# A change to a kernel

A Trainium2 kernel in raw Bass. Each change is traced through the code before it is run; then its result is given, and at the end why.

## The inputs

From the reference program:

~~~python
D_MODEL = 1024
BATCH = 1
SEQ = 512
DEPTH = 1
N_HEADS = 8
QK_NOPE_DIM = 64
QK_ROPE_DIM = 32
V_HEAD_DIM = 64
Q_LORA_RANK = 256
KV_LORA_RANK = 128
ATTN_WIDTH = N_HEADS * V_HEAD_DIM
CONV_WIDTH = 512
CONV_K = 3
N_BRANCH = 2
BRANCH_WIDTH = 512
D_FF = 2816
N_SUB = 3
ROPE_THETA = 10000.0
Q_BLOCK = 128
EPS = 1e-6
IN_COLS = Q_LORA_RANK + KV_LORA_RANK + QK_ROPE_DIM + 3 * CONV_WIDTH + N_BRANCH * D_MODEL
GRID_W = 64
CTX_LEN = 256
D_FOURIER = 256
FOURIER_GROUPS = 4
D_CONV = 256
CONV_WIDTH_2 = 31
N_NA_HEADS = 8
NA_HEAD_DIM = 64
D_NA = N_NA_HEADS * NA_HEAD_DIM
WIN_ROWS = 8
WIN_COLS = 16
QKV_START = D_FOURIER + 2 * D_CONV
KV_START = QKV_START + D_NA
D_IN = QKV_START + 3 * D_NA
D_MIX = D_FOURIER + D_CONV + D_NA
D_FF_2 = 4 * D_MODEL
N_MOD = 6
RMS_EPS = 1e-6
LN_EPS = 1e-5
_drawn_inputs = setup_inputs
def setup_inputs(seed=0):
    out = dict(first_inputs(seed))
    for name, value in second_inputs(seed + 1).items():
        if name != "x":
            out[name + "_2"] = value
    return out
def setup_inputs(seed=0):
    import zlib
    import numpy as np
    out = dict(_drawn_inputs(seed))
    spreads = {}
    factors = {'b_ada': 2.979,
     'q_a_norm': 8.0,
     'kv_a_norm': 8.0,
     'q_norm_nope': 8.0,
     'k_norm_nope': 8.0,
     'q_norm_rope': 8.0,
     'k_norm_rope': 8.0,
     'norm1_g_2': 4.511,
     'conv_dw_b_2': 30.781,
     'conv_norm_g_2': 20.909,
     'conv_norm_b_2': 49.707,
     'conv_pw_b_2': 44.007,
     'na_rpb_2': 8.0,
     'norm2_g_2': 3.664}
    for name, (base, spread) in spreads.items():
        noise = np.random.default_rng([zlib.crc32(name.encode()), seed]).standard_normal(out[name].shape)
        drawn = base * np.exp(spread * noise) if base else spread * noise
        out[name] = __import__('jax').numpy.asarray(drawn.astype(out[name].dtype))
    for name, factor in factors.items():
        out[name] = (out[name] * factor).astype(out[name].dtype)
    return out
~~~

## The kernel

This version passes the check below. Parts that the changes do not touch are left out, as marked.

~~~python
import numpy as np
import concourse.bass as bass
from concourse import mybir
from contextlib import ExitStack, contextmanager
F32 = mybir.dt.float32
F32R = mybir.dt.float32r
I32 = mybir.dt.int32
ALU = mybir.AluOpType
ACT = mybir.ActivationFunctionType
AX = mybir.AxisListType
P = 128
D = 1024
KC = D // P
S = 512
TT = S // P
CTX = 256
FF = 2816
EPS, LN_EPS = 1e-6, 1e-5
H = 8
DN, DR, DV = 64, 32, 64
# ... lines 21 to 23 left out
COLS, ROWS = 64, 8
WIN = 16
# ... lines 26 to 35 left out
DH = 64
# ... lines 37 to 40 left out
RING = 4
LEAD = 3
# ... lines 43 to 51 left out
U_GATE = U_CONV + 12
U_BRANCH = U_GATE + 16
# ... lines 54 to 57 left out
U_OUT2 = U_IN2 + 18
# ... lines 59 to 68 left out
        self.sem, self.n, self.it, self.per, self.start = sem, 0, None, 0, 0
    def enter(self, it, per):
        self.it, self.per, self.start = it, per, self.n
    def leave(self, times):
        assert self.n == self.start + self.per, (self.sem, self.n, self.start, self.per)
        self.n, self.it = self.start + self.per * times, None
# ... lines 75 to 78 left out
def loop(eng, times, *tallies):
    if times == 1:
        yield 0
        return
    with eng.Fori(0, times) as it:
        for t, per in tallies:
            t.enter(it, per)
        yield it
        for t, per in tallies:
            t.leave(times)
def block_pair_kernel(nc, a, out):
    with ExitStack() as ctx:
# ... lines 91 to 100 left out
        X = sb("X", [P, KC * S])
        H_HI = sb("H_HI", [P, KC * S], F32R)
        H_LO = sb("H_LO", [P, KC * S], F32R)
# ... lines 104 to 107 left out
        A_HI = sb("A_HI", [P, KC * S], F32R)
        A_LO = sb("A_LO", [P, KC * S], F32R)
# ... lines 110 to 124 left out
        SQ = sb("SQ", [P, 2 * S])
        UN = sb("UN", [P, 2 * S])
        NRM = sb("NRM", [P, 4 * S], over=where["SQ"])
        RINV = sb("RINV", [P, S])
# ... lines 129 to 139 left out
        GATES = sb("GATES", [P, 2 * KC * S], over=scratch)
# ... lines 141 to 143 left out
        QTOK = sb("QTOK", [P, TT * H * DQ], over=scratch + 2 * KC * S * 4)
        KTOK = sb("KTOK", [P, TT * H * DQ], over=where["QTOK"] + TT * H * DQ * 4)
        KRF = sb("KRF", [P, S], over=where["QTOK"])
        V = sb("V", [P, TT * H * DV], over=where["QTOK"])
# ... lines 148 to 203 left out
        PT2 = sb("PT2", [P, 4 * S], over=where["H_LO"] + 4 * S * 4)
        assert where["PT2"] + 4 * S * 4 <= where["H_LO"] + KC * S * 4
        PROB2 = sb("PROB2", [P, 4 * S], over=where["SQ"])
# ... lines 207 to 216 left out
        bank = [ctx.enter_context(nc.psum_tensor(f"bank{i}", [P, S], F32)) for i in range(8)]
# ... lines 218 to 222 left out
        strip_done = sem("strip_done")
        bank_free = sem("bank_free")
# ... lines 225 to 258 left out
        dve_seq = sem("dve_seq")
# ... lines 260 to 279 left out
        neg_ready = sem("neg_ready")
        exp_done = sem("exp_done")
# ... lines 282 to 286 left out
        olo_ready = sem("olo_ready")
# ... lines 288 to 320 left out
        ft_act = sem("ft_act")
# ... lines 322 to 335 left out
        def chunk(t, k, n=S):
            return t[:, bass.ds(k * n, n)]
        def heads(t):
            return t.rearrange("p (h d) -> p h d", h=H)
        def soft_pair(p, i):
            return STAT[:, 160 + p % 2 * 6 + 2 * i:160 + p % 2 * 6 + 2 * i + 2]
# ... lines 342 to 407 left out
        def _(sp):
            def load_strip(u, slot, src):
                dst = strip_of(RAW, slot)[:, 0:src.shape[1] * src.shape[2]]
                sp.wait_ge(lo_ready, u + 1)
                sp.dma_start(dst.rearrange("p (k n) -> p k n", k=src.shape[1]), src).then_inc(raw_in[slot], 16)
            def load_gem(slot, src):
                dst = GBUF[:, slot * KC * GEM:(slot + 1) * KC * GEM].rearrange("p (k n) -> p k n", k=KC)
                sp.dma_start(dst, src).then_inc(gem_in[slot], 16)
# ... lines 416 to 422 left out
            def load_ffn(u, f, seq, w13, w2, src):
                for part, (c0, chunks) in enumerate(FFN_PARTS):
                    ups, tile_up, downs, tile_down = GEM_PLAN[f][part]
                    per = up_turn(ups, chunks)
                    def turn(it):
# ... lines 428 to 492 left out
            for part in (0, 2, 1):
                u = U_CONV + 4 * (0, 2, 1)[part]
                for m in range(4):
                    if part == 0 and m == 3:
                        sp.wait_ge(strip_done, U_LATENT + RING + RING)
                    load_strip(u + m, m, w_in[:, :, i3 + part * CW + m * P:i3 + part * CW + (m + 1) * P])
                if part == 0:
                    sp.wait_ge(strip_done, U_LATENT + RING)
# ... lines 501 to 510 left out
            for s, col in enumerate(IN2_COLS):
                load_strip(U_IN2 + s, (U_IN2 + s) % RING, w_in2[:, :, col:col + P])
                if s == 8:
                    sp.wait_ge(strip_done, U_IN2 + 1 + RING)
# ... lines 515 to 577 left out
        def _(pe):
            def wait_strip(u):
                pe.wait_ge(lo_ready, u + (1 + RING))
                pe.wait_ge(bank_free, u + 1)
            def products(dst, slot, blocks, hi, lo, n, cols=P, first=True, last=True):
                for i, (b, k) in enumerate(blocks):
                    w_hi = W_HI[:, slot * STRIP + b * cols:slot * STRIP + (b + 1) * cols]
                    w_lo = W_LO[:, slot * STRIP + b * cols:slot * STRIP + (b + 1) * cols]
                    x_hi, x_lo = hi[:, k * n:(k + 1) * n], lo[:, k * n:(k + 1) * n]
                    pe.matmul(dst, w_hi, x_hi, start=first and i == 0, stop=False)
                    pe.matmul(dst, w_hi, x_lo, start=False, stop=False)
                    mm = pe.matmul(dst, w_lo, x_hi, start=False, stop=last and i == len(blocks) - 1)
                return mm
            def strip(u, slot, hi, lo, chunks=KC, n=S, cols=P, each=None):
                wait_strip(u)
                for k in range(chunks):
                    if each is not None:
                        pe.wait_ge(each[0], each[1] + k + 1)
                    mm = products(bank[slot][0:cols, 0:n], slot, [(k, k)], hi, lo, n, cols,
                                  first=k == 0, last=k == chunks - 1)
                mm.then_inc(strip_done, 1)
            def strips(u0, count, hi, lo, chunks=KC, n=S, each=None):
                with loop(pe, count // RING) as it:
                    for j in range(RING):
                        strip(it * RING + (u0 + j), (u0 + j) % RING, hi, lo, chunks, n, each=each if j == 0 else None)
            def narrow_strip(u, slot, hi, lo):
# ... lines 604 to 610 left out
                mm.then_inc(strip_done, 1)
            def first_strips(u0, hi, lo, each):
# ... lines 613 to 615 left out
                for k in range(KC):
# ... lines 617 to 622 left out
                    for s, cut in zip(slots, at):
                        mm = pe.matmul(bank[s][:, :], W_HI[:, cut], chunk(lo, k), start=False, stop=k == KC - 1)
                        if k == KC - 1:
                            mm.then_inc(strip_done, 1)
            def begin(u0, hi, lo, each):
# ... lines 628 to 647 left out
                for s in range(RING):
                    products(bank[s][:, :], s, [(KC - 1, KC - 1)], hi, lo, S, first=False).then_inc(strip_done, 1)
            def new_strips(u0, count, hi, lo, each):
                first_strips(u0, hi, lo, each)
                strip(u0 + LEAD, (u0 + LEAD) % RING, hi, lo)
                strips(u0 + RING, count - RING, hi, lo)
# ... lines 654 to 656 left out
            pe.sem_inc(strip_done, RING)
            def keep_warm(count, b=7):
                for _ in range(count):
                    pe.matmul(bank[b][:, 0:P], IDENT[:, :], ONES[:, :], start=True, stop=True)
            def stat(b=4, warm=4):
# ... lines 662 to 664 left out
                keep_warm(warm)
# ... lines 666 to 669 left out
            def spread(warm=4):
                keep_warm(warm)
# ... lines 672 to 676 left out
                keep_warm(2 * warm)
            def fold(c0, c1, tiles):
                pe.wait_ge(gem_done, tiles)
                for r in range(4):
                    mm = pe.matmul(bank[5][32 * r:32 * r + 32, c0:c1], SUM32[:, :],
                                   FOLDED[:, 4 * c0 + r:4 * c1:4], start=True, stop=True)
# ... lines 683 to 687 left out
            def ffn(u, after_up, after_down):
                for i, (_, chunks) in enumerate(FFN_PARTS):
                    if u == U_FFN0:
                        begin(u, H_HI, H_LO, normed())
                        strips(u + RING, 2 * chunks - RING, H_HI, H_LO)
                    elif i == 0:
                        new_strips(u, 2 * chunks, H_HI, H_LO, normed())
                    else:
                        strips(u, 2 * chunks, H_HI, H_LO)
                    u += 2 * chunks
                    after_up[i]()
# ... lines 699 to 705 stand in the diff
                    if p < pairs:
                        scores(p, lambda i: pe.wait_ge(exp_done, n0 + 2 * p - 3 + i) if p >= 2 else None)
                    meanwhile(p)
                    if 0 <= p - 2 < pairs:
                        m = p - 2
                        for i in range(2):
                            pe.wait_ge(prob_ready, n0 + 2 * m + i + 1)
                            if m >= 1:
                                pe.wait_ge(pt_ready, n0 + 2 * m - 1 + i)
                            for k in range(keys(m)):
# ... lines 716 to 721 stand in the diff
                        pe.wait_ge(pt_ready, n0 + 2 * m + 2)
                        if c >= 2 and j == 0:
                            pe.wait_ge(olo_ready, c0 + c - 1)
                        for k in range(keys(m)):
                            for i in range(2):
                                at = (m % 2 * 2 + i) * S + k * P
# ... lines 728 to 736 stand in the diff
                first_strips(U_LATENT, H_HI, H_LO, normed())
                narrow_strip(U_LATENT + 3, (U_LATENT + 3) % RING, H_HI, H_LO)
                strips(U_CONV, 4, H_HI, H_LO)
                pe.wait_ge(lat_sq, 3)
                pe.matmul(bank[4][:, :], ONES[:, :], SQ[:, 0:S], start=True, stop=False)
# ... lines 742 to 747 left out
                strips(U_CONV + 4, 8, H_HI, H_LO)
# ... lines 749 to 765 left out
                strips(U_GATE, 2 * KC, H_HI, H_LO)
# ... lines 767 to 776 left out
                pe.wait_ge(bank_free, U_BRANCH + RING)
                def scores(p, free):
# ... lines 779 to 784 left out
                def make_values(step):
                    if step != 1:
                        return
                    for n in range(2 * H, 2 * H + TT):
                        t = n - 2 * H
                        pe.wait_ge((turn_act, turn_dve)[n % 2], n // 2 - 1)
                        pe.matmul(bank[4 + n % 4][:, :], CKVT[:, t * P:(t + 1) * P],
# ... lines 792 to 806 stand in the diff
                pe.wait_ge(ctx_ready, 2)
                for i, b in enumerate((4, 6, 7, 5)):
                    if b == 5:
                        pe.wait_ge(ctx_mod, 1)
                    for k in (2 * i, 2 * i + 1):
                        for t in range(2):
                            mm = pe.transpose(bank[b][:, k % 2 * CTX + t * P:k % 2 * CTX + (t + 1) * P],
                                              CTOK[:, t * D + k * P:t * D + (k + 1) * P], IDENT[:, :])
                    mm.then_inc(ctx_turned, 1)
            def mixer2():
                pe.wait_ge(clo_ready, KC)
                strips(U_CTX, 4, C_HI, C_LO, n=CTX)
                stat(warm=0)
                strip(U_CTX + 4, U_CTX % RING, C_HI, C_LO, n=CTX)
                spread(warm=0)
                for j in range(1, 4):
                    strip(U_CTX + 4 + j, (U_CTX + j) % RING, C_HI, C_LO, n=CTX)
# ... lines 824 to 845 left out
                pe.wait_ge(bank_free, U_OUT2 + RING)
# ... lines 847 to 850 left out
                for t in range(2):
                    pe.wait_ge((vw_act, vw_dve)[t], 3)
                    for c in range(4):
                        mm = pe.transpose(bank[4 + t][:, c * P:(c + 1) * P], VTC[:, c * CTX + t * P:c * CTX + (t + 1) * P],
# ... lines 855 to 887 left out
                                       start=t + c == 0, stop=t + c == TT)
                mm.then_inc(ln_sum, 1)
                over_tokens(1)
                turn_biases(range(6, H))
                pe.wait_ge(ln_inv, 1)
                for t in range(TT):
# ... lines 894 to 900 stand in the diff
                        pe.wait_ge(act_ready, 2)
                        for i, (w, x) in enumerate(((PW, ACC), (WF, FT))):
                            for m in range(2):
                                for c in range(2):
                                    mm = pe.matmul(bank[4 + 2 * i + m][:, :], w[:, (2 * c + m) * P:(2 * c + m + 1) * P], chunk(x, c),
                                                   start=c == 0, stop=c == 1)
                                mm.then_inc(mix_done, 1)
                        pe.wait_ge(mixed, 6)
                    if step == 3:
                        pe.wait_ge(mixed, 8)
# ... lines 911 to 917 stand in the diff
                            head = slice(DH * i, DH * i + DH)
                            if part:
# ... lines 920 to 934 stand in the diff
                for part in range(MLP_PARTS):
                    u = U_MLP + 2 * KC * part
                    if part == 0:
                        new_strips(u, KC, H_HI, H_LO, normed())
                    else:
                        strips(u, KC, H_HI, H_LO)
                    if part < MLP_PARTS - 1:
                        strips(u + KC, KC, A_HI, A_LO, each=widened(KC))
                        continue
                    strips(u + KC, RING, A_HI, A_LO, each=widened(KC))
                    for j in range(RING, KC):
                        strip(u + KC + j, (u + j) % RING, A_HI, A_LO)
# ... lines 947 to 1013 left out
        def _(act):
            def split_hi(u, slot, turn):
                act.wait_ge(raw_in[slot], turn * 16 + 16)
                act.wait_ge(strip_done, u + 1)
                act.activation(strip_of(W_HI, slot), strip_of(RAW, slot), ACT.Copy).then_inc(hi_ready, 1)
# ... lines 1019 to 1022 left out
            silu, ahi, un = Tally(silu_ready), Tally(ahi_ready), Tally(un_ready)
            std, nhi, hsum = Tally(stat_ready), Tally(nhi_ready), Tally(head_sum)
            def square(k, j):
                act.activation(SQ[:, j * S:(j + 1) * S], chunk(X, k), ACT.Square).then_inc(sq_ready, 1)
# ... lines 1027 to 1029 left out
            def norm(shift, between=None):
                for k in range(KC):
                    act.wait_ge(un_ready, un.add())
# ... lines 1033 to 1036 left out
            def ffn_up(u0, chunks):
                def turn(it, u0, c0, split=0):
                    for p in range(2):
# ... lines 1040 to 1043 left out
                        act.wait_ge(strip_done, it * RING + (g + 1 + RING))
                        act.activation(SG[:, p * S:(p + 1) * S], bank[g % RING][:, :], ACT.Silu).then_inc(silu_ready, 1)
                        act.wait_ge(bank_free, it * RING + (g + 2 + RING))
                        act.activation(chunk(A_HI, it * 2 + (c0 + p)), HF[:, p * S:(p + 1) * S], ACT.Copy).then_inc(ahi_ready, 1)
                if u0 == U_FFN0:
                    turn(0, u0, 0, split=1)
                    with loop(act, chunks // 2 - 1) as it:
                        turn(it, u0 + RING, 2)
                else:
                    with loop(act, chunks // 2) as it:
                        turn(it, u0, 0)
            def down(u0, squares=None):
# ... lines 1056 to 1065 left out
                with loop(act, KC // RING) as it:
                    for j in range(RING):
                        split_next(u0, it, j)
            def attend(turn, keys, prob, pt, output, meanwhile):
                pairs = TT * H // 2
                p0, n0 = turn * pairs, turn * 2 * pairs
                for p in range(pairs + 4):
                    if 0 <= p - 2 < pairs:
                        m = p - 2
                        if m >= 2:
                            act.wait_ge(pv_done, p0 + m - 1)
                        for i in range(2):
                            act.wait_ge(prob_turned, n0 + 2 * m + i + 1)
                            act.activation(chunk(pt, m % 2 * 2 + i)[:, 0:keys(m)], bank[4 + i][:, 0:keys(m)], ACT.Copy).then_inc(pt_ready, 1)
# ... lines 1080 to 1086 stand in the diff
                    if p >= 7 and (p - 3) % TT == 0:
                        c = (p - 3) // TT - 1
                        act.wait_ge(pv_done, p0 + (c + 1) * TT)
                        output(c, bank[6 + c % 2][:, :]).then_inc(ohi_ready, 1)
            def mixer1():
                token_rms()
# ... lines 1093 to 1103 left out
                act.activation(RINV[:, :], bank[5][:, :], ACT.Sqrt, bias=CONST[:, 0:1], scale=1.0 / KR).then_inc(lat_std, 1)
                with loop(act, 2) as it:
# ... lines 1106 to 1121 left out
                with loop(act, TT, (hsum, 1)) as t:
# ... lines 1123 to 1125 left out
                    for j in range(RING):
                        split_next(U_GATE, t, j)
                        act.wait_ge(strip_done, t * RING + (U_GATE + j + 1 + RING))
                        act.activation(chunk(GATES, t * RING + j), bank[(U_GATE + j) % RING][:, :],
# ... lines 1130 to 1139 left out
                def values():
                    for n in range(2 * H, 2 * H + TT, 2):
                        act.wait_ge(turned, n + 1)
                        act.activation(chunk(V, n - 2 * H), bank[4 + n % 4][:, :], ACT.Copy).then_inc(turn_act, 1)
# ... lines 1144 to 1151 left out
            def mixer2():
                act.wait_ge(gem_done, T_2)
                def context_strip(s):
                    split_next(U_CTX, 0, s)
                    act.wait_ge(strip_done, U_CTX + s + 1 + RING)
                    dst = KT2[:, s * KEYS + S:(s + 1) * KEYS] if s < 4 else chunk(VTC, s - 4, CTX)
                    act.activation(dst, bank[(U_CTX + s) % RING][:, 0:CTX], ACT.Copy).then_inc(bank_free, 1)
# ... lines 1159 to 1166 left out
                for s in range(len(IN2_COLS)):
# ... lines 1168 to 1170 left out
                    if s in (2, 4):
                        act.wait_ge(strip_done, u + 1 + RING)
# ... lines 1173 to 1176 left out
                    if s >= 6:
                        act.wait_ge(strip_done, u + 1 + RING)
                        part, c = (s - 6) // 4, (s - 6) % 4
# ... lines 1180 to 1213 left out
                act.activation(by_token(chunk(FT, 0)), by_residue(bank[0][:, :]), ACT.Copy).then_inc(ft_act, 1)
# ... lines 1215 to 1230 left out
            def mlp():
                token_rms()
                norm(M_2 + 3 * KC)
                for part in range(MLP_PARTS):
                    u = U_MLP + 2 * KC * part
                    with loop(act, KC // RING) as it:
                        for j in range(RING):
                            split_next(u, it, j)
                            act.wait_ge(strip_done, it * RING + (u + j + 1 + RING))
# ... lines 1240 to 1252 left out
            def copy_x(n):
                act.wait_ge(x_turned, n + 1)
                act.activation(chunk(X, X_ORDER[n]), bank[X_ORDER[n]][:, :], ACT.Copy).then_inc(x_act, 1)
# ... lines 1256 to 1281 left out
            for k in range(KC):
                act.wait_ge(un_ready, un.add())
# ... lines 1284 to 1295 left out
            for i, (_, chunks) in enumerate(FFN_PARTS):
# ... lines 1297 to 1308 left out
                if i == 1:
                    for k in range(KC):
                        act.wait_ge(ctx_full, k + 1)
                        act.activation(chunk(C_HI, k, CTX), chunk(HF, k % 4, CTX), ACT.Copy).then_inc(chi_ready, 1)
# ... lines 1313 to 1321 left out
        def _(dve):
            seq = Tally(dve_seq)
            def after(ins):
                ins.then_inc(dve_seq, 1)
                dve.wait_ge(dve_seq, seq.add())
# ... lines 1327 to 1345 left out
            def gem_tile(slot, vec, at):
                g = GBUF[:, slot * KC * GEM:(slot + 1) * KC * GEM]
                acc = GACC[:, 0:GEM], GACC[:, GEM:]
                for k in range(KC):
                    if k < 2:
                        ins = dve.tensor_scalar(acc[k], g[:, k * GEM:(k + 1) * GEM], CSIL[:, vec + k:vec + k + 1], None, ALU.mult)
                    else:
                        dve.wait_ge(dve_seq, seq.add(0) - 1)
# ... lines 1354 to 1356 left out
                    ins.then_inc(dve_seq, 1)
                    seq.add()
                dve.wait_ge(dve_seq, seq.add(0))
# ... lines 1360 to 1363 left out
            def gem_step(slot, seq_no, vec, at, also=None):
                dve.wait_ge(gem_in[slot], gem_of[slot].add(16))
# ... lines 1366 to 1369 left out
                gem_tile(slot, vec, at).then_inc(gem_done, 1)
# ... lines 1371 to 1383 left out
            def norm(factor, shift, between=None):
                dve.wait_ge(rinv_ready, rinv.add())
                start = h_own.n
                def normed(k):
                    if k >= 4:
                        dve.wait_ge(h_ready, start + k - 3)
                    dve.scalar_tensor_tensor(out=chunk(NRM, k % 4), in0=chunk(X, k), scalar=AMOD[:, factor + k:factor + k + 1],
                                             in1=bank[4][:, :], op0=ALU.mult, op1=ALU.mult).then_inc(un_ready, 1)
# ... lines 1392 to 1402 left out
            def ffn_up(u0, chunks, ups, seq_no, vec, tile, also):
# ... lines 1404 to 1406 left out
                def turn(it, skip=False):
                    for c in range(per):
# ... lines 1409 to 1413 left out
                        dve.wait_ge(strip_done, it * 2 * per + (g + 2 + RING))
                        dve.tensor_tensor(HF[:, p * S:(p + 1) * S], SG[:, p * S:(p + 1) * S], bank[(g + 1) % RING][:, :],
                                          ALU.mult).then_inc(bank_free, 2)
# ... lines 1417 to 1419 left out
                        dve.tensor_tensor(chunk(A_LO, it * per + c), HF[:, p * S:(p + 1) * S],
                                          chunk(A_HI, it * per + c).bitcast(F32), ALU.subtract).then_inc(alo_ready, 1)
                        if ups and c < GEM_RING:
                            gem_step(c, it * GEM_RING + (seq_no + c), vec, tile(it, c), also if c % 2 else None)
                if u0 == U_FFN0:
                    turn(0, skip=True)
                    for it in range(1, chunks // per):
                        turn(it)
                else:
                    with loop(dve, chunks // per, (silu, per), (ahi, per), (alo_own, per), *gem) as it:
                        turn(it)
            def down(u0, gate, gate0, seq_no=0, vec=None, tile=None, gem_at=()):
                def turn(it, strips):
                    for j in strips:
                        split_next(u0, it, j)
                        dve.wait_ge(strip_done, it * RING + (u0 + j + 1 + RING))
                        dve.scalar_tensor_tensor(out=chunk(X, it * RING + j), in0=bank[(u0 + j) % RING][:, :],
                                                 scalar=gate[:, bass.ds(it * RING + (gate0 + j), 1)],
                                                 in1=chunk(X, it * RING + j), op0=ALU.mult, op1=ALU.add).then_inc(bank_free, 1)
                        if u0 + KC == STRIPS:
                            dve.wait_ge(bank_free, u0 + j + 1 + RING)
                            dve.tensor_scalar(chunk(YT, j), chunk(X, j), COL1[:, V_FIN + j:V_FIN + j + 1], None,
                                              ALU.mult).then_inc(y_ready, 1)
# ... lines 1443 to 1445 left out
                if gem_at or u0 + KC == STRIPS:
                    turn(0, range(KC))
                else:
                    with loop(dve, KC // RING) as it:
                        turn(it, range(RING))
            def ffn(u, f, seq_no, vec, gate0, also, after_up, after_down):
                for part, (_, chunks) in enumerate(FFN_PARTS):
                    ups, tile_up, downs, tile_down = GEM_PLAN[f][part]
                    ffn_up(u, chunks, ups, seq_no, vec, tile_up, also)
                    after_up[part]()
                    u, seq_no = u + 2 * chunks, seq_no + ups
                    down(u, GHALF, gate0, seq_no, vec, tile_down, GEM_AFTER if downs else ())
                    after_down[part]()
                    u, seq_no = u + KC, seq_no + downs
            def attend(turn, keys, masked, prob, output, meanwhile):
# ... lines 1461 to 1467 stand in the diff
                    dve.tensor_scalar(probs, probs, soft_pair(m, 2)[:, i:i + 1], None, ALU.mult).then_inc(prob_ready, 1)
                for p in range(pairs + 4):
                    if turn == 0:
# ... lines 1471 to 1477 stand in the diff
                                after(dve.reciprocal(soft_pair(p - 1, 2)[:, i:i + 1], soft_pair(p - 1, 1)[:, i:i + 1]))
                                normalized(p - 1, i)
                    else:
# ... lines 1481 to 1487 stand in the diff
                                maximum(p, i)
                        if 0 <= p - 1 < pairs:
                            dve.wait_ge(exp_done, n0 + 2 * (p - 1) + 2)
                            after(dve.reciprocal(soft_pair(p - 1, 2), soft_pair(p - 1, 1)))
                            for i in range(2):
                                normalized(p - 1, i)
                    if p == 1:
                        meanwhile()
                    if p >= 7 and (p - 3) % TT == 0:
                        c = (p - 3) // TT - 1
                        dve.wait_ge(ohi_ready, c0 + c + 1)
                        output(c, bank[6 + c % 2][:, :]).then_inc(olo_ready, 1)
            def mixer1():
                token_factors()
                norm(A_1 + KC, 24)
                for j in range(4):
                    split_next(U_LATENT, 0, j)
                    dve.wait_ge(strip_done, U_LATENT + j + 1 + RING)
# ... lines 1506 to 1511 left out
                for j in range(4):
                    split_next(U_CONV, 0, j)
                    dve.wait_ge(strip_done, U_CONV + j + 1 + RING)
# ... lines 1515 to 1517 left out
                after(dve.reciprocal(RINV[:, :], RINV[:, :]))
                for k in range(2):
                    after(dve.scalar_tensor_tensor(out=chunk(CQT, k), in0=chunk(CQT, k), scalar=COL1[:, V_QA + k:V_QA + k + 1],
                                                   in1=UN[:, S:2 * S], op0=ALU.mult, op1=ALU.mult))
                after(dve.scalar_tensor_tensor(out=CKVT[:, :], in0=CKVT[:, :], scalar=COL1[:, V_KVA:V_KVA + 1],
                                               in1=RINV[:, :], op0=ALU.mult, op1=ALU.mult))
# ... lines 1524 to 1526 left out
                for j in range(4):
                    split_next(U_CONV + 4, 0, j)
                    dve.wait_ge(strip_done, U_CONV + 4 + j + 1 + RING)
                    ins = dve.tensor_tensor(ub[j][:, CK - 1:], bank[(U_CONV + j) % RING][:, :], chunk(XV, j), ALU.mult)
# ... lines 1531 to 1533 left out
                    after(dve.tensor_scalar(chunk(XV, j), ub[j][:, 0:S], taps[0], None, ALU.mult))
                    for t in range(1, CK):
                        after(dve.scalar_tensor_tensor(out=chunk(XV, j), in0=ub[j][:, t:t + S], scalar=taps[t],
                                                       in1=chunk(XV, j), op0=ALU.mult, op1=ALU.add))
# ... lines 1538 to 1555 left out
                for j in range(4):
                    split_next(U_CONV + 8, 0, j)
                    dve.wait_ge(strip_done, U_CONV + 8 + j + 1 + RING)
                    dve.tensor_tensor(chunk(XV, j), bank[(U_CONV + j) % RING][:, :], chunk(XV, j), ALU.mult).then_inc(bank_free, 1)
# ... lines 1560 to 1573 left out
                def scaled(x, inv, w):
                    after(dve.tensor_tensor(x, x, over_features(inv, x.shape[2]), ALU.mult))
                    after(dve.tensor_tensor(x, x, over_heads(w, x.shape[1]), ALU.mult))
                def rotated(x, t, tmp):
# ... lines 1578 to 1581 left out
                    dve.tensor_tensor(m[0], x1, cos, ALU.mult)
                    dve.tensor_tensor(m[1], x2, sin, ALU.mult)
                    dve.tensor_tensor(m[2], x2, cos, ALU.mult)
                    after(dve.tensor_tensor(m[3], x1, sin, ALU.mult))
                    dve.tensor_tensor(x1, m[0], m[1], ALU.subtract)
                    after(dve.tensor_tensor(x2, m[2], m[3], ALU.add))
                with loop(dve, TT, (seq, 14), (hsq, 3), (hstd, 2)) as t:
# ... lines 1589 to 1592 left out
                    dve.tensor_reduce(STAT[:, 0:H], heads(TQ0[:, :])[:, :, 0:DN], AX.X, ALU.add)
                    dve.tensor_reduce(STAT[:, H:2 * H], TQ1[:, 0:H * DN].rearrange("p (h d) -> p h d", h=H), AX.X, ALU.add)
                    dve.tensor_reduce(STAT[:, 2 * H:3 * H], heads(TQ0[:, :])[:, :, DN:], AX.X, ALU.add)
                    dve.tensor_reduce(STAT[:, 3 * H:3 * H + 1], TQ1[:, H * DN:H * DN + DR], AX.X, ALU.add).then_inc(head_sum, 1)
# ... lines 1597 to 1601 left out
                    rotated(q[:, :, DN:], t, RINV[:, :])
# ... lines 1603 to 1612 left out
                def values():
                    for n in range(2 * H + 1, 2 * H + TT, 2):
                        dve.wait_ge(turned, n + 1)
                        dve.tensor_copy(chunk(V, n - 2 * H), bank[4 + n % 4][:, :]).then_inc(turn_dve, 1)
                def masked(p, i, scores):
                    own = scores[:, p % TT * P:(p % TT + 1) * P]
                    return dve.tensor_tensor(own, own, CAUSAL[:, :], ALU.add)
                attend(0, lambda p: (p % TT + 1) * P, masked, PROB,
                       lambda c, src: dve.tensor_tensor(chunk(A_LO, c), src, chunk(A_HI, c).bitcast(F32), ALU.subtract), values)
                with loop(dve, KC // RING, (seq, 2 * RING)) as it:
                    for j in range(RING):
# ... lines 1624 to 1631 stand in the diff
                        dve.tensor_tensor(chunk(H_LO, it * RING + j), un, chunk(H_HI, it * RING + j).bitcast(F32),
                                          ALU.subtract).then_inc(mlo_ready, 1)
                down(U_OUT, MOD, 40)
            def mixer2():
                for s in range(4):
                    split_next(U_CTX, 0, s)
# ... lines 1638 to 1646 left out
                def convolve(count):
                    for c, t in taps[:count]:
                        tap, v = COL3[:, 2 * t + c:2 * t + c + 1], cv[c][:, t:t + S]
                        if t == 0:
                            ins = dve.tensor_scalar(chunk(ACC, c), v, tap, COL1[:, V_DWB + c:V_DWB + c + 1], ALU.mult, ALU.add)
                        else:
                            ins = dve.scalar_tensor_tensor(out=chunk(ACC, c), in0=v, scalar=tap, in1=chunk(ACC, c),
                                                           op0=ALU.mult, op1=ALU.add)
# ... lines 1655 to 1661 left out
                for s in range(len(IN2_COLS)):
                    u = U_IN2 + s
                    split_next(U_IN2, 0, s)
                    if s < 2:
                        dve.wait_ge(strip_done, u + 1 + RING)
# ... lines 1667 to 1676 left out
                    elif s in (3, 5):
                        c = s // 2 - 1
                        dve.wait_ge(strip_done, u + 1 + RING)
                        dve.wait_ge(sig_ready, c + 1)
                        ins = dve.tensor_tensor(cv[c][:, PAD2:PAD2 + S], bank[u % RING][:, :], SQ[:, c * S:(c + 1) * S], ALU.mult)
# ... lines 1682 to 1687 left out
                def biases(heads):
                    for h in heads:
                        dve.wait_ge(rpb_turned, h + 1)
                        span = bank[BIAS_BANKS[h]][:, 0:SPAN]
                        for v in range(3):
                            first = WIN - v * WIN // 2
# ... lines 1694 to 1706 left out
                for c in range(2):
                    dve.scalar_tensor_tensor(out=chunk(ACC, c), in0=bank[4][:, :], scalar=-1.0 / CW2, in1=chunk(ACC, c),
                                             op0=ALU.mult, op1=ALU.add).then_inc(dev_ready, 1)
# ... lines 1710 to 1716 left out
                for c in range(2):
                    dve.tensor_tensor(chunk(ACC, c), chunk(ACC, c), bank[4][:, :], ALU.mult).then_inc(z_ready, 1)
# ... lines 1719 to 1736 left out
            def mlp():
                token_factors()
                norm(A_2 + KC, M_2 + 3 * KC)
                for part in range(MLP_PARTS):
                    u = U_MLP + 2 * KC * part
                    with loop(dve, KC // RING, (silu, RING), (ahi, RING), (alo_own, RING)) as it:
                        for j in range(RING):
# ... lines 1744 to 1748 left out
                            dve.tensor_tensor(hf, SG[:, j % 2 * S:(j % 2 + 1) * S], bank[(u + j) % RING][:, :],
                                              ALU.mult).then_inc(bank_free, 1)
# ... lines 1751 to 1770 left out
            def context_rms():
                dve.wait_ge(ctx_std, 1)
                after(dve.reciprocal(STAT[:, 204:206], STAT[:, 200:202]))
                for j in range(2):
                    dve.tensor_scalar(CTOK[:, j * D:(j + 1) * D], CTOK[:, j * D:(j + 1) * D], STAT[:, 204 + j:205 + j], None,
                                      ALU.mult).then_inc(ctx_ready, 1)
            def context():
# ... lines 1778 to 1780 left out
                for k in range(KC + 1):
                    if k < KC:
# ... lines 1783 to 1785 left out
                        dve.tensor_scalar(chunk(HF, k % 4, CTX), bank[(4, 6, 7, 5)[k // 2]][:, k % 2 * CTX:(k % 2 + 1) * CTX],
                                          AMOD[:, A_CTX + k:A_CTX + k + 1], MOD[:, M_CTX + k:M_CTX + k + 1],
                                          ALU.mult, ALU.add).then_inc(ctx_full, 1)
                    if k >= 1:
                        dve.wait_ge(chi_ready, k)
                        dve.tensor_tensor(chunk(C_LO, k - 1, CTX), chunk(HF, (k - 1) % 4, CTX),
                                          chunk(C_HI, k - 1, CTX).bitcast(F32), ALU.subtract).then_inc(clo_ready, 1)
# ... lines 1793 to 1795 left out
            def copy_x(n):
                dve.wait_ge(x_turned, n + 1)
                dve.tensor_copy(chunk(X, X_ORDER[n]), bank[X_ORDER[n]][:, :]).then_inc(x_dve, 1)
# ... lines 1799 to 1815 left out
            for k in range(KC):
# ... lines 1817 to 1824 left out
                dve.scalar_tensor_tensor(out=chunk(NRM, k % 4), in0=chunk(X, k), scalar=AMOD[:, A_1 + k:A_1 + k + 1],
                                         in1=bank[4][:, :], op0=ALU.mult, op1=ALU.mult).then_inc(un_ready, 1)
# ... lines 1827 to 1843 left out
            for t in range(TT):
                dve.wait_ge(y_turned, TT + t + 1)
                dve.tensor_scalar(YTOK[:, t * D + S:(t + 1) * D], bank[t][:, :], RMS[:, TT + t:TT + t + 1],
                                  None, ALU.mult).then_inc(ytok_dve, 1)
# ... lines 1848 to 1852 left out
def constants():
    f = 1.0 / np.float32(10000) ** (np.arange(0, DR, 2, dtype=np.float32) / np.float32(DR))
    feat = np.arange(DH)
    turn = 2 * np.pi * np.outer(feat, feat) / DH
    two = np.kron(np.eye(2), np.cos(turn)), np.kron(np.eye(2), np.sin(turn))
    tok = np.arange(S)
    turn = 2 * np.pi * (np.outer(tok, tok) % S) / S
# ... lines 1860 to 1862 left out
    for v, (tile, w) in enumerate(((0, 0), (1, 8), (3, 32))):
        col, key = QC * tile + np.arange(P)[:, None] % QC, w + np.arange(KW)[None, :]
        first = np.clip(col - WIN // 2, 0, COLS - WIN)
# ... lines 1866 to 1886 left out
~~~

## The check

Each version is built for the chip and then run in the instruction-level simulator with its race detector on. The run must end, and the outputs must be finite and agree with the reference within bounds. A version can fail by a data race, a semaphore race, a deadlock, NaN or inf, wrong values, a read of memory that it has not written, or a refusal by the build. The simulator fills memory that was never written with NaN and refuses most reads of bytes that still belong to an earlier tile. The race detector takes semaphore waits and drains, with what follows from them, as order. Queue order serves between TensorE's matmuls and transposes, except in the row-tile case below; on another engine it does not order a compute instruction's write after an earlier compute instruction's read, whatever the distance. It also counts as data races, when nothing orders them, two engines on one PSUM bank and 32-partition quadrant, reads included; two matmuls from different row tiles of one tiling mode into one bank and quadrant; and two Pool instructions in which different Q7 cores both read or both write the same 16 partitions, the cores being counted from each operand's start partition. A wait on an engine's compute instruction covers its earlier compute instructions. Most reads of SBUF or PSUM bytes last written under another tensor's name are refused, padding included.

## Change 1, to the kernel above

~~~diff
--- before.py
+++ after.py
@@ -699,7 +699,7 @@
                     strips(u, KC, A_HI, A_LO, chunks, each=widened(chunks))
                     u += KC
                     after_down[i]()
-            def attend(turn, scores, keys, prob, pt, values, meanwhile):
+            def attend(turn, scores, keys, prob, pt, values, meanwhile, ahead):
                 pairs = TT * H // 2
                 p0, n0, c0 = turn * pairs, turn * 2 * pairs, turn * H // 2
                 for p in range(pairs + 3):
@@ -716,6 +716,11 @@
                                 at = (m % 2 * 2 + i) * S + k * P
                                 mm = pe.transpose(bank[4 + i][:, k * P:(k + 1) * P], prob[:, at:at + P], IDENT[:, :])
                             mm.then_inc(prob_turned, 1)
+                            if p == pairs and i == 0:
+                                pe.wait_ge(exp_done, n0 + 2 * pairs - 2)
+                                ahead(0, 0, 1)
+                            if p == pairs + 1 and i == 0:
+                                ahead(0, 3, 4)
                     if p >= 3:
                         m = p - 3
                         c, j = m // TT, m % TT
@@ -728,9 +733,13 @@
                                 mm = pe.matmul(bank[6 + c % 2][DH * i:DH * i + DH, j * P:(j + 1) * P], values(2 * c + i, j, k),
                                                pt[:, at:at + P], start=k == 0, stop=k == keys(m) - 1)
                         mm.then_inc(pv_done, 1)
+                    if p == pairs:
+                        ahead(0, 1, 3)
+                    if p == pairs + 1:
+                        ahead(1, 0, 2)
+                ahead(1, 2, 4)
                 pe.wait_ge(exp_done, n0 + 2 * pairs)
-                keep_warm(8, 0)
-                pe.wait_ge(olo_ready, c0 + H // 2)
+                ahead(2, 0, 4)
             def mixer1():
                 stat()
                 spread()
@@ -792,15 +801,23 @@
                                   UKV[:, :].rearrange("p (h d) -> p h d", h=H)[:, :, DN:], start=True, stop=True).then_inc(turned, 1)
                     pe.wait_ge(turn_act, H + TT // 2)
                     pe.wait_ge(turn_dve, H + TT // 2)
+                def convolved(j, first, last):
+                    slot = (U_BRANCH + j) % RING
+                    if first == 0:
+                        wait_strip(U_BRANCH + j)
+                    products(bank[slot][:, :], slot, [(4 + k, 4 + k) for k in range(first, last)], A_HI, A_LO, S,
+                             first=first == 0, last=last == 4)
                 attend(0, scores, lambda p: p % TT + 1, PROB, PT,
-                       lambda h, j, k: V[:, (k * H + h) * DV:(k * H + h + 1) * DV], make_values)
-                with loop(pe, KC // RING) as it:
-                    for j in range(RING):
-                        u = it * RING + (U_BRANCH + j)
-                        slot = (U_BRANCH + j) % RING
-                        wait_strip(u)
-                        products(bank[slot][:, :], slot, [(k, k) for k in range(4)], A_HI, A_LO, S)
-                        products(bank[4 + slot][:, :], slot, [(k, k) for k in range(4, KC)], A_HI, A_LO, S).then_inc(strip_done, 1)
+                       lambda h, j, k: V[:, (k * H + h) * DV:(k * H + h + 1) * DV], make_values, convolved)
+                for j in range(KC):
+                    slot = (U_BRANCH + j) % RING
+                    if j >= LEAD:
+                        convolved(j, 0, 4)
+                    for k in range(4):
+                        if j == 0:
+                            pe.wait_ge(olo_ready, k + 1)
+                        mm = products(bank[4 + slot][:, :], slot, [(k, k)], A_HI, A_LO, S, first=k == 0, last=k == 3)
+                    mm.then_inc(strip_done, 1)
                 new_strips(U_OUT, KC, H_HI, H_LO, (mhi_ready, 0, mlo_ready, 0))
             def context():
                 fold(M_CTX, M_COLS, T_2)
@@ -894,7 +911,6 @@
                     mm = pe.matmul(bank[4][:, t * P:(t + 1) * P], LNR[:, TT + t:TT + t + 1].to_broadcast([P, P]), IDENT[:, :],
                                    start=True, stop=True)
                 mm.then_inc(ln_sum, 1)
-                pe.wait_ge(ft_act, 1)
                 def make_outputs(step):
                     if step == 1:
                         pe.wait_ge(bias_ready, H)
@@ -911,7 +927,8 @@
                 def scores(p, free):
                     c, j = p // TT, p % TT
                     free(1)
-                    if p == 0:
+                    if p == 1:
+                        pe.wait_ge(ft_act, 1)
                         pe.wait_ge(ft_dve, 1)
                     for part in range(2):
                         for i in range(2):
@@ -920,15 +937,28 @@
                                 key = KT2[head, c * KEYS + S:(c + 1) * KEYS]
                             else:
                                 key = KT2[head, c * KEYS:c * KEYS + S].rearrange("p (r c) -> p r c", r=ROWS)[:, :, NEAR[j]:NEAR[j] + KW]
-                            mm = pe.matmul(bank[p % 2 * 2 + i][:, part * CTX:(part + 1) * CTX],
+                            mm = pe.matmul(bank[(p + 1) % 2 * 2 + i][:, part * CTX:(part + 1) * CTX],
                                            Q2[head, c * S + j * P:c * S + (j + 1) * P], key, start=True, stop=True)
                     mm.then_inc(score_done, 2)
                 def values(h, j, k):
                     if k < 2:
                         return VW[:, ((2 * j + k) * H + h) * DH:((2 * j + k) * H + h + 1) * DH]
                     return VC[:, ((k - 2) * H + h) * DH:((k - 2) * H + h + 1) * DH]
-                attend(1, scores, lambda p: 4, PROB2, PT2, values, make_outputs)
-                strips(U_OUT2, KC, A_HI, A_LO)
+                def gathered(j, first, last):
+                    slot = (U_OUT2 + j) % RING
+                    if first == 0:
+                        wait_strip(U_OUT2 + j)
+                    products(bank[slot][:, :], slot, [(k, k) for k in range(first, last)], A_HI, A_LO, S, first=first == 0, last=False)
+                attend(1, scores, lambda p: 4, PROB2, PT2, values, make_outputs, gathered)
+                for j in range(KC):
+                    slot = (U_OUT2 + j) % RING
+                    if j >= LEAD:
+                        gathered(j, 0, 4)
+                    for k in range(4, KC):
+                        if j == 0:
+                            pe.wait_ge(olo_ready, H // 2 + k - 3)
+                        mm = products(bank[slot][:, :], slot, [(k, k)], A_HI, A_LO, S, first=False, last=k == KC - 1)
+                    mm.then_inc(strip_done, 1)
             def mlp():
                 stat()
                 spread()
@@ -1080,7 +1110,7 @@
                     if p < pairs:
                         for i in range(2):
                             act.wait_ge(neg_ready, n0 + 2 * p + i + 1)
-                            act.activation(chunk(prob, p % 2 * 2 + i)[:, 0:keys(p)], bank[p % 2 * 2 + i][:, 0:keys(p)], ACT.Exp,
+                            act.activation(chunk(prob, p % 2 * 2 + i)[:, 0:keys(p)], bank[(p + turn) % 2 * 2 + i][:, 0:keys(p)], ACT.Exp,
                                            bias=soft_pair(p, 0)[:, i:i + 1], accum_out=soft_pair(p, 1)[:, i:i + 1]).then_inc(exp_done, 1)
                     if p == 1:
                         meanwhile()
@@ -1461,7 +1491,7 @@
                 pairs = TT * H // 2
                 p0, n0, c0 = turn * pairs, turn * 2 * pairs, turn * H // 2
                 def maximum(p, i):
-                    dve.tensor_reduce(soft_pair(p, 0)[:, i:i + 1], bank[p % 2 * 2 + i][:, 0:keys(p)], AX.X, ALU.max,
+                    dve.tensor_reduce(soft_pair(p, 0)[:, i:i + 1], bank[(p + turn) % 2 * 2 + i][:, 0:keys(p)], AX.X, ALU.max,
                                       negate=True).then_inc(neg_ready, 1)
                 def normalized(m, i):
                     probs = chunk(prob, m % 2 * 2 + i)[:, 0:keys(m)]
@@ -1471,7 +1501,7 @@
                         for i in range(2):
                             if p < pairs:
                                 dve.wait_ge(score_done, n0 + 2 * p + i + 1)
-                                after(masked(p, i, bank[p % 2 * 2 + i]))
+                                after(masked(p, i, bank[(p + turn) % 2 * 2 + i]))
                                 maximum(p, i)
                             if 0 <= p - 1 < pairs:
                                 dve.wait_ge(exp_done, n0 + 2 * (p - 1) + i + 1)
@@ -1481,7 +1511,7 @@
                         if p < pairs:
                             dve.wait_ge(score_done, n0 + 2 * p + 2)
                             for i in range(2):
-                                masked(p, i, bank[p % 2 * 2 + i]).then_inc(dve_seq, 1)
+                                masked(p, i, bank[(p + turn) % 2 * 2 + i]).then_inc(dve_seq, 1)
                                 seq.add()
                             for i in range(2):
                                 dve.wait_ge(dve_seq, seq.add(0) - 1 + i)
@@ -1624,8 +1654,8 @@
                         b, un = (U_BRANCH + j) % RING, UN[:, j % 2 * S:(j % 2 + 1) * S]
                         split_next(U_BRANCH, it, j)
                         dve.wait_ge(strip_done, it * RING + (U_BRANCH + j + 1 + RING))
-                        after(dve.tensor_tensor(un, bank[b][:, :], chunk(GATES, it * RING + j), ALU.mult))
-                        after(dve.tensor_tensor(RINV[:, :], bank[4 + b][:, :], chunk(GATES, it * RING + (KC + j)), ALU.mult))
+                        after(dve.tensor_tensor(un, bank[4 + b][:, :], chunk(GATES, it * RING + j), ALU.mult))
+                        after(dve.tensor_tensor(RINV[:, :], bank[b][:, :], chunk(GATES, it * RING + (KC + j)), ALU.mult))
                         dve.sem_inc(bank_free, 1)
                         dve.tensor_tensor(un, un, RINV[:, :], ALU.add).then_inc(merged, 1)
                         dve.wait_ge(mhi_ready, it * RING + (j + 1))
~~~

### Trace

1. The hunks in order.
 - PE `attend`: new argument `ahead`.
 - Two calls between the transposes of i=0 and i=1: `ahead(0, 0, 1)` behind a wait on `exp_done`, and `ahead(0, 3, 4)`.
 - The tail: `ahead(0,1,3)`, `ahead(1,0,2)`, `ahead(1,2,4)`, `ahead(2,0,4)`. `keep_warm(8, 0)` and the closing `olo_ready` wait go.
 - PE mixer1: `convolved` puts A chunks 4..7 in `bank[slot]`; an unrolled loop puts chunks 0..3 in `bank[4 + slot]`, with `olo_ready` waits at j=0.
 - PE mixer2: the `ft_act`/`ft_dve` waits move to p=1, and scores go to `bank[(p + 1) % 2 * 2 + i]`. `gathered` plus an unrolled loop replaces `strips(U_OUT2, ...)`.
 - ACT and DVE `attend`: banks indexed by `(p + turn)`.
 - DVE merge: `bank[b]` and `bank[4 + b]` swapped.

2. Trips at the end of `attend`, pairs=16.
 - p=16: m=14, transposes i=0, wait `exp_done >= n0+30`, `ahead(0,0,1)`, transposes i=1, PV m=13, `ahead(0,1,3)`.
 - p=17: m=15, transposes i=0, `ahead(0,3,4)`, transposes i=1, PV m=14, `ahead(1,0,2)`.
 - p=18: no transposes, PV m=15.
 - After the loop: `ahead(1,2,4)`, wait `n0+32`, `ahead(2,0,4)`.
 
 Block ranges are 0-1, 1-3, 3-4 for j=0; 0-2, 2-4 for j=1; 0-4 for j=2. Each block appears once, and start is set only at `first == 0`.

3. Do interleaved groups clear each other? The Trainium skill's PSUM page says a `first_mm` clears the whole bank on the quadrants it writes. Transposes write banks 4 and 5, PV banks 6 and 7, and the early products banks 0..3. No two open groups share a bank, so no partial sum is lost.

4. Which bank does j get? `load_strip(u + m, m, ...)` with u=U_CONV gives U_CONV%4=0. U_BRANCH=U_CONV+28 is therefore also 0 modulo 4, so j=0,1,2 use banks 0,1,2. In turn 0, p=14 scores sit in banks 0,1 and p=15 in 2,3. `exp_done >= n0+30` covers both exponentials of p=14, and each waited on `neg_ready`, after DVE's mask and maximum. Banks 0,1 are free. Bank 2 follows the `n0+32` wait.

5. Turn 1: U_OUT2=U_IN2+18. The definition of U_IN2 is left out. If it is a multiple of 4, as the groups of 4 and 8 strips suggest, j=0,1,2 use slots 2,3,0. With the flip, p=14 uses (15%2)*2=2,3 and p=15 uses 0,1. The order then fits the same two `exp_done` waits.

6. Are the flipped indices complete? PE turn 1 scores, ACT Exp, DVE `maximum` and both `masked` calls carry the parity. PROB and `soft_pair` keep p%2, and those are separate buffers. `free(1)` at p waits `exp_done >= n0+2p-2`, the end of p-2, which uses the same bank pair. Turn 0 adds 0. No consumer reads the wrong bank.

7. Are the strip weights ready that early, or does PE wait for DVE for ever? `wait_strip` needs `lo_ready >= u+5`. DVE's order is `split_next(U_LATENT, 0, j)` and then a wait on strip j's `strip_done`. PE's `first_strips` computes several strips chunk by chunk before any completes, so splitting only the current strip there would stall the passing kernel. `split_next` must work ahead, at most a ring ahead. With `LEAD` = 3, `split_next(U_IN2, 0, s)` up to s=17 thus reaches U_OUT2+2, before `attend`. For U_BRANCH the gate splits come before the branch splits in the `lo_ready` order. The branch loop follows `attend` directly and the values callback has none, so they precede `attend`. The `bank_free` part is covered by the printed waits `U_BRANCH + RING` and `U_OUT2 + RING`.

8. Can the new `exp_done` wait deadlock? ACT's exp of p=14 comes after its copies for m=12, which need `prob_turned` from PE trip 14 and `pv_done` p0+11 from trip 13. Both precede trip 16. Exp of p=15 needs m=13, from PE trip 15. The chain moves.

9. Are the operands written? Turn 0 early products read A chunks 4..7, the convolution branch. Their producers' lines are partly left out, but they belong to work before `attend`. The `exp_done` wait covers ACT's earlier work and, through `neg_ready`, DVE's. In turn 0 `output(c, ...)` touches, of the A chunks, only `chunk(A_HI, c)` and `chunk(A_LO, c)`, c in 0..3. Turn 1 early products read chunks 0..3; PE waits `mixed >= 8` at step 3. Chunks 4..7 are read only after `olo_ready` 5..8, one per k, which matches c0=4.

10. The new mixer1 tail: j=0 writes bank 4, last read by the ACT copy for m=15; PV m=15 waited `pt_ready >= n0+32`, so banks 4 and 5 are free. Banks 6 and 7 come at j=2,3, after j=0 waited `olo_ready` 1..4, hence after both output readers. For j=4..7 `convolved(j, 0, 4)` runs `wait_strip`; DVE increments `bank_free` only after both merge reads have completed through `after`. j=3 calls `convolved` and bank 3 is free by `n0+32`. `strip_done` rises once per j, as before.

11. The DVE swap: chunks 0..3 (attention) are now in `bank[4 + b]`, times gate `j`; chunks 4..7 are in `bank[b]`, times gate `KC + j`. Previously the same pairing held with the banks exchanged. Values agree.

12. The moved waits: p=0 now writes banks 2,3 without `ft_act` or `ft_dve`. The printed FT copy reads `bank[0]`, which p=1 overwrites after the wait. DVE's FT source line is left out. Could another reader still hold bank 2 or 3? The strip reads are closed by `bank_free >= U_OUT2+RING`. `biases` reads `bank[BIAS_BANKS[h]]`, and that table is left out. `bias_ready >= H` is waited just before `make_outputs` writes banks 4..7, which points to the last heads living there, but does not prove it. If heads 6,7 used banks 2,3, p=0 could collide with DVE's bias read. Q2 and KT2 are covered by `bank_free`, and FT is read only at step 1, after p=1's waits.

13. Semaphores: `exp_done` is raised by ACT alone, and `olo_ready` and `lo_ready` by one engine each, so no new wait can be met by mixed increments. The removed `keep_warm(8, 0)` only wrote bank 0.

14. Nothing printed fails. The riskiest new access is the turn 1 p=0 score write into banks 2,3 ahead of the FT waits. `pe.wait_ge(bank_free, U_OUT2+RING)` closes it for strips; the bias banks remain open in unprinted lines. The early products into p=14's banks close at `pe.wait_ge(exp_done, n0 + 2 * pairs - 2)`. The forecast is a pass, with a bank race as the main alternative.

Verdict before the run: it passes the check (chance of passing: 73 in 100).

### Result

The version passed the check. It also gave the right result on a Trainium2 chip.

## Why change 1 passed

A near version failed with a data race:

~~~text
PsumBankConflict: PSUM bank conflict (core 0): PE WRITE(bank2) and the earlier Activation READ(bank2) both use PSUM bank 2, partitions 0-31, and nothing orders them: the earlier instruction is Activation instruction #656 and engine PE is only synchronized with Activation instructions through #654.
Prior Instruction I-9622 : ACT Activation wait:S[neg_ready]>=63 out=[dt.float32@PROB2_136_set+1024:[[2048, 128], [1, 512]], dt.float32@STAT_70_set+168:[[256, 128], [1, 1]]] in=[dt.float32@bank2_set:[[512, 128], [1, 512]], dt.float32@STAT_70_set+166:[[256, 128], [1, 1]], 1, 0] func=ActivationFunctionType.Exp  update:S[exp_done]++1
[cut]
~~~

From that version to this one (the hunks that bear on the fault; 3 others are left out):

~~~diff
--- before.py
+++ after.py
@@ -938,5 +938,5 @@
                             else:
                                 key = KT2[head, c * KEYS:c * KEYS + S].rearrange("p (r c) -> p r c", r=ROWS)[:, :, NEAR[j]:NEAR[j] + KW]
-                            mm = pe.matmul(bank[p % 2 * 2 + i][:, part * CTX:(part + 1) * CTX],
+                            mm = pe.matmul(bank[(p + 1) % 2 * 2 + i][:, part * CTX:(part + 1) * CTX],
                                            Q2[head, c * S + j * P:c * S + (j + 1) * P], key, start=True, stop=True)
                     mm.then_inc(score_done, 2)
@@ -1111,5 +1111,5 @@
                         for i in range(2):
                             act.wait_ge(neg_ready, n0 + 2 * p + i + 1)
-                            act.activation(chunk(prob, p % 2 * 2 + i)[:, 0:keys(p)], bank[p % 2 * 2 + i][:, 0:keys(p)], ACT.Exp,
+                            act.activation(chunk(prob, p % 2 * 2 + i)[:, 0:keys(p)], bank[(p + turn) % 2 * 2 + i][:, 0:keys(p)], ACT.Exp,
                                            bias=soft_pair(p, 0)[:, i:i + 1], accum_out=soft_pair(p, 1)[:, i:i + 1]).then_inc(exp_done, 1)
                     if p == 1:
@@ -1492,5 +1492,5 @@
                 p0, n0, c0 = turn * pairs, turn * 2 * pairs, turn * H // 2
                 def maximum(p, i):
-                    dve.tensor_reduce(soft_pair(p, 0)[:, i:i + 1], bank[p % 2 * 2 + i][:, 0:keys(p)], AX.X, ALU.max,
+                    dve.tensor_reduce(soft_pair(p, 0)[:, i:i + 1], bank[(p + turn) % 2 * 2 + i][:, 0:keys(p)], AX.X, ALU.max,
                                       negate=True).then_inc(neg_ready, 1)
                 def normalized(m, i):
@@ -1512,5 +1512,5 @@
                             dve.wait_ge(score_done, n0 + 2 * p + 2)
                             for i in range(2):
-                                masked(p, i, bank[p % 2 * 2 + i]).then_inc(dve_seq, 1)
+                                masked(p, i, bank[(p + turn) % 2 * 2 + i]).then_inc(dve_seq, 1)
                                 seq.add()
                             for i in range(2):
~~~

The weak place is the first early product of turn 1. At p=16, PE waits `pe.wait_ge(exp_done, n0 + 2 * pairs - 2)` and calls `ahead(0, 0, 1)`. With n0=32 that is 62, which covers both Exps of p=14 and neither of p=15. With `U_OUT2 = U_IN2 + 18` and `U_IN2`, whose line is left out, taken as a multiple of 4, the first slot is 2, so the bank written must be the one p=14 used.

`bank[(p + 1) % 2 * 2 + i]` in `scores`, matched by `bank[(p + turn) % 2 * 2 + i]` in the turn 1 readers, puts p=14 in banks 2 and 3, and p=15 in 0 and 1. Strips 0 and 1 then fit the wait at 62, and strip 2, in bank 0, follows the wait at 64.

The near version kept `bank[p % 2 * 2 + i]`. Its message names the Exp that waits `neg_ready>=63`: 32+2p+i+1=63 gives p=15, i=0, reading bank2. PE was synchronized through #654, two before #656: the copies of m=13 stand just before that Exp, and PE's `pt_ready` wait for m=14, i=0 reaches the first of them. The write is therefore likely `ahead(0, 0, 1)`.

The deciding rule, two engines on one bank and quadrant with nothing ordering them, comes from the message and from the Trainium skill's PSUM page.

The trace in hindsight. The forecast was right for the right reason. Steps 4 to 6 decided it: slots, Exp counts and bank parity recounted together. One sentence of step 3 is false: "No two open groups share a bank". The PV loop runs `for i in range(2)` inside `for k`, so both heads' groups are open at once in bank 6 or 7. They lie on different quadrants, partitions 0-63 and 64-127, so no `first_mm` clears the other group's bits and the step's conclusion stands.

Step 5 rested on the left-out value of `U_IN2`; the message's bank2 bears out a first slot of 2. Step 7's "a ring ahead" was inferred from left-out lines; the pass shows the weights arrive in time, not that exact distance. Step 12 left the bias banks open; the pass shows no checked conflict at the p=0 writes to banks 2 and 3. Step 9 also leaned on unprinted producers of A chunks, and the run found no race there.

To carry over. When work is started early in PSUM banks that a two-deep rotation still uses, match the first slot modulo the ring with the bank parity of the last trip the wait covers, separately for each call of the shared routine.
